# A change to a kernel

A Trainium2 kernel in raw Bass. Each change is traced through the code before it is run; then its result is given, and at the end why.

## The inputs

From the reference program:

~~~python
D_MODEL = 1024
BATCH = 1
SEQ = 256
DEPTH = 1
D_MIX = D_MODEL
D_ATTN = D_MIX // 2
HEAD_DIM_ATTN = 64
N_HEADS_ATTN = D_ATTN // HEAD_DIM_ATTN
D_MLSTM = D_MIX - D_ATTN
HEAD_DIM_MLSTM = 128
N_HEADS_MLSTM = D_MLSTM // HEAD_DIM_MLSTM
IN_SPLITS = (D_ATTN, 2 * D_ATTN, 3 * D_ATTN, 3 * D_ATTN + D_MLSTM, 3 * D_ATTN + 2 * D_MLSTM,
             3 * D_ATTN + 3 * D_MLSTM, 3 * D_ATTN + 3 * D_MLSTM + N_HEADS_MLSTM)
D_IN = 3 * D_ATTN + 3 * D_MLSTM + 2 * N_HEADS_MLSTM
DILATED_BRANCHES = ((128, 1), (512, 4), (2048, 16))
MAX_WINDOW = 2048
Q_BLOCK = 128
CONV_K = 4
MLSTM_CHUNK = 64
N_EXPERTS = 32
TOP_K = 4
D_FF = D_MODEL
SWIGLU_LIMIT = 7.0
SWIGLU_ALPHA = 1.702
EXPERT_BLOCK = 128
EPS = 1e-6
kernel_name = 'hybrid_dilated_attn_mlstm_moe'
_drawn_inputs = setup_inputs
def setup_inputs(seed: int = 0) -> dict:
    key = jax.random.key(seed)
    ks = jax.random.split(key, 20)
    def nrm(k, shape, scale):
        return scale * jax.random.normal(k, shape, jnp.float32)
    L = DEPTH
    return {
        'x': nrm(ks[0], (BATCH, SEQ, D_MODEL), 1.0),
        'norm1_g': 1.0 + nrm(ks[1], (L, D_MODEL), 0.1),
        'w_in': nrm(ks[2], (L, D_MODEL, D_IN), D_MODEL ** -0.5),
        'q_norm_g': 1.0 + nrm(ks[3], (L, HEAD_DIM_ATTN), 0.1),
        'k_norm_g': 1.0 + nrm(ks[4], (L, HEAD_DIM_ATTN), 0.1),
        'conv_w': nrm(ks[5], (L, CONV_K, D_MLSTM), CONV_K ** -0.5),
        'conv_b': nrm(ks[6], (L, D_MLSTM), 0.02),
        'w_mq': nrm(ks[7], (L, N_HEADS_MLSTM, HEAD_DIM_MLSTM, HEAD_DIM_MLSTM), HEAD_DIM_MLSTM ** -0.5),
        'w_mk': nrm(ks[8], (L, N_HEADS_MLSTM, HEAD_DIM_MLSTM, HEAD_DIM_MLSTM), HEAD_DIM_MLSTM ** -0.5),
        'b_igate': nrm(ks[9], (L, N_HEADS_MLSTM), 0.1),
        'b_fgate': jnp.linspace(3.0, 6.0, N_HEADS_MLSTM)[None, :] + nrm(ks[10], (L, N_HEADS_MLSTM), 0.1),
        'mh_norm_g': 1.0 + nrm(ks[11], (L, N_HEADS_MLSTM, HEAD_DIM_MLSTM), 0.1),
        'w_out': nrm(ks[12], (L, D_MIX, D_MODEL), D_MIX ** -0.5),
        'norm2_g': 1.0 + nrm(ks[13], (L, D_MODEL), 0.1),
        'w_router': nrm(ks[14], (L, D_MODEL, N_EXPERTS), D_MODEL ** -0.5),
        'b_router': nrm(ks[15], (L, N_EXPERTS), 0.01),
        'w_gate_up': nrm(ks[16], (L, N_EXPERTS, D_MODEL, 2 * D_FF), D_MODEL ** -0.5),
        'b_gate_up': nrm(ks[17], (L, N_EXPERTS, 2 * D_FF), 0.02),
        'w_down': nrm(ks[18], (L, N_EXPERTS, D_FF, D_MODEL), D_FF ** -0.5),
        'b_down': nrm(ks[19], (L, N_EXPERTS, D_MODEL), 0.02),
    }
def setup_inputs(seed=0):
    import zlib
    import numpy as np
    out = dict(_drawn_inputs(seed))
    spreads = {}
    factors = {'b_igate': 64.0, 'b_gate_up': 5.54, 'b_down': 6.461}
    for name, (base, spread) in spreads.items():
        noise = np.random.default_rng([zlib.crc32(name.encode()), seed]).standard_normal(out[name].shape)
        drawn = base * np.exp(spread * noise) if base else spread * noise
        out[name] = __import__('jax').numpy.asarray(drawn.astype(out[name].dtype))
    for name, factor in factors.items():
        out[name] = (out[name] * factor).astype(out[name].dtype)
    return out
~~~

## The kernel

This version passes the check below. Parts that the changes do not touch are left out, as marked.

~~~python
from contextlib import ExitStack
import numpy as np
import concourse.bass as bass
from concourse import mybir
F32 = mybir.dt.float32
BF16 = mybir.dt.bfloat16
I32 = mybir.dt.int32
U32 = mybir.dt.uint32
ALU = mybir.AluOpType
ACT = mybir.ActivationFunctionType
AX = mybir.AxisListType
P = 128
SEQ = 256
D = 1024
T = SEQ // P
KD = D // P
HALF = D // 2
BANK = 512
HA, DA = 8, 64
HM, DM = 4, 128
TAPS = 4
NE, TOPK = 32, 4
FF = D
CAP = 64
ACC = (2, 3, 4, 5)
TURN = (0, 1, 6, 7)
RUN = 2
DRUN = 4
GUN = KD // RUN
DN = KD // DRUN
KINDS = GUN + DN
PIECES = 12
PIECE = RUN * 2 * FF
LAP = 2
LAPS = 14
LAST = NE - 1 - LAP * LAPS
SINGLE = 5
PAIR_LAPS = 11
FINE = SINGLE + LAP * PAIR_LAPS
HALVES = 2
TINT = (1, 0)
PAIRS = HA // 2
ROUNDS = SEQ // CAP
LIMIT, ALPHA = 7.0, 1.702
EPS = 1e-6
MASKED = -1e30
TAKEN = 1000.0
# ... lines 48 to 54 stand in the diff
COLS_AT = 3 * P
R_G1, R_G2, R_MH, R_CB, R_CW, R_QG, R_KG, R_G2_RUN, R_BI, R_BF, COLS = 0, 8, 16, 20, 24, 40, 41, 42, 50, 51, 52
IN_BLOCKS = (0, HALF, 3 * HALF, 2 * HALF, 4 * HALF, 5 * HALF)
def attention_bias():
    p = np.arange(P)[:, None]
    dist = np.concatenate([p - np.arange(P)[None], p + P - np.arange(SEQ)[None]], 1)
    count = np.zeros(dist.shape)
    for window, dil in ((128, 1), (512, 4), (2048, 16)):
        count += (dist >= 0) & (dist <= window) & (dist % dil == 0)
    slopes = 2.0 ** (-8.0 * np.arange(1, HA + 1) / HA)
    bias = np.where(count > 0, np.log(np.maximum(count, 1)), MASKED)[:, None, :] - slopes[None, :, None] * dist[:, None, :]
    return np.where(count[:, None, :] > 0, bias, MASKED).astype(np.float32)
def tint(n):
    return TINT[(n - 1) % LAP]
LOAD_ORDER = [(n, k) for n in range(NE - 2) for k in range(KINDS)] + [(n, k) for n in (NE - 2, NE - 1) for k in range(GUN)] \
    + [(n, GUN + c) for n in (NE - 2, NE - 1) for c in range(DN)]
TURN_OF = {nk: i for i, nk in enumerate(LOAD_ORDER)}
def piece_of(n, k):
    return TURN_OF[n, k] % PIECES
def by_pairs(n):
    return SINGLE <= n < FINE
IN_HALVES = (0, 1, GUN)
def signals_of(n, k):
    if by_pairs(n):
        return int(k % 2 == 0)
    return 2 if n == HALVES and k in IN_HALVES else 1
def signals_through(n, k):
    s = piece_of(n, k)
    return sum(signals_of(*nk) for i, nk in enumerate(LOAD_ORDER[:TURN_OF[n, k] + 1]) if i % PIECES == s)
# ... lines 84 to 90 stand in the diff
        def sem(name):
            return ctx.enter_context(nc.semaphore(name))
        ring = sb("ring", [P, PIECES * PIECE])
        def gu_half(s):
            return ring[:, s * PIECE:(s + 1) * PIECE].rearrange("p (j n) -> p j n", j=RUN)
        def down_piece(s):
            return ring[:, s * PIECE:(s + 1) * PIECE].rearrange("p (k n) -> p k n", k=DRUN)
        last_piece = ring[:, piece_of(NE - 1, KINDS - 1) * PIECE:(piece_of(NE - 1, KINDS - 1) + 1) * PIECE]
        win = ring[:, 0:4 * PIECE].rearrange("p (b k n) -> p b k n", b=WINS, k=KD)
        wout = [ring[:, s * PIECE:(s + 1) * PIECE].rearrange("p (k n) -> p k n", k=4) for s in (8, 10)]
        half = 4 * PIECE
        place = [half]
        def in_second_half(words):
            at = place[0]
            place[0] += words
            assert place[0] <= 8 * PIECE
            return ring[:, at:at + words]
        PADW = SEQ + TAPS - 1
        qk_n = in_second_half(2 * T * HALF).rearrange("p (s t n) -> p s t n", s=2, t=T)
        conv = in_second_half(HM * SEQ).rearrange("p (h n) -> p h n", h=HM)
        wm = in_second_half(2 * HM * DM).rearrange("p (s h n) -> p s h n", s=2, h=HM)
        wqk = wm[:, 0]
        assert place[0] == half + PIECE
        bias_a = in_second_half(HA * SW).rearrange("p (h n) -> p h n", h=HA)
        v_a = in_second_half(T * HALF).rearrange("p (t n) -> p t n", t=T)
        assert place[0] == half + 2 * PIECE
        qk_t = in_second_half(2 * 4 * SEQ).rearrange("p (s j n) -> p s j n", s=2, j=4)
        qm_t = in_second_half(HM * SEQ).rearrange("p (h n) -> p h n", h=HM)
        xc = in_second_half(HM * SEQ).rearrange("p (h n) -> p h n", h=HM)
        xm = in_second_half(HM * PADW).rearrange("p (h n) -> p h n", h=HM)
        vm = in_second_half(T * HM * (DM + 1)).rearrange("p (t h n) -> p t h n", t=T, h=HM)
        km_t = in_second_half(HM * SEQ).rearrange("p (h n) -> p h n", h=HM)
# ... lines 123 to 129 stand in the diff
        pt_a = attn_tmp[:, 2 * SW:4 * SW].rearrange("p (b n) -> p b n", b=2)
        sq = attn_tmp[:, 0:2 * HALF].rearrange("p (b n) -> p b n", b=2)
        ht = ring[:, 11 * PIECE:11 * PIECE + KD * SEQ].rearrange("p (k n) -> p k n", k=KD)
        mix_flat = ring[:, 11 * PIECE + KD * SEQ:12 * PIECE]
        mix_t = mix_flat.rearrange("p (k n) -> p k n", k=KD)
        rows_i, rows_f, rows_l, rows_b, ones_r = (mix_flat[:, i * SEQ:(i + 1) * SEQ] for i in range(5))
        late = sb("late", [P, 2 * BANK])
        om = late[:, :].rearrange("p (t n) -> p t n", t=T)
        sq_x = late[:, :]
        rr = late[:, 0:T * P].rearrange("p (t n) -> p t n", t=T)
        bdn = late[:, 0:BANK]
        act_t = late[:, 0:BANK]
        y_sb = late[:, BANK:2 * BANK]
        xe_flat = sb("xe_t", [P, BANK])
        xe_t = xe_flat[:, :].rearrange("p (k n) -> p k n", k=KD)
        last_t = xe_flat[:, :]
        slot_i = xe_flat[:, 0:2 * CAP].bitcast(I32)
        expert_i = xe_flat[:, 2 * CAP:2 * CAP + NE].bitcast(I32)
        s_sb = sb("s_sb", [P, len(TINT), SEQ])
        gate_t = s_sb[:, 1, 0:P]
        fold_r = s_sb[:, 1, :].rearrange("p (s h n) -> p s h n", s=2, h=HM)
        bgu = sb("bgu", [P, BANK])
        row_of = sb("row_of", [P, CAP])
        pickg = sb("pickg", [P, T, 2 * CAP])
        pick = sb("pick", [P, T, CAP])
        gate_buf = sb("gate_c", [P, BANK])
        gate_c = gate_buf[:, :]
        wif = gate_buf[:, 0:KD * NE].rearrange("p (k n) -> p k n", k=KD)
        sel = gate_buf[:, KD * NE:KD * NE + P]
        eq, eqg = (gate_buf[:, i * T * TOPK * NE:(i + 1) * T * TOPK * NE].rearrange("p (t j e) -> p t j e", t=T, j=TOPK)
                   for i in range(2))
        part_t = gate_buf[:, T * TOPK * NE:T * TOPK * NE + T * P].rearrange("p (t n) -> p t n", t=T)
        sig_buf = sb("sig_g", [P, BANK])
        sig_g = sig_buf[:, :]
# ... lines 164 to 168 left out
        wr_br = up_buf[:, 0:KD * NE + NE]
        wr = up_buf[:, 0:KD * NE].rearrange("p (k n) -> p k n", k=KD)
        br = up_buf[:, KD * NE:KD * NE + NE]
        eps = sb("eps", [P, 1])
        qkg = sb("qkg", [P, 2])
        ident = sb("ident", [P, P])
        ones = sb("ones", [P, P])
        before = s_sb[:, 0, 0:P]
        slot = sb("slot", [P, 2 * CAP])
        expert_no = sb("expert_no", [P, NE])
        vec = sb("vec", [P, COLS])
        g2_run = vec[:, R_G2_RUN:R_G2_RUN + KD]
        fold = sb("fold", [P, NE])
        ss1 = sb("ss1", [P, T])
        rs1 = sb("rs1", [P, T])
        eps_x = sb("eps_x", [P, T])
        small = pickg[:, :, :].rearrange("p t n -> p (t n)")
        ssqk, rsqk = (small[:, i * 2 * T * HA:(i + 1) * 2 * T * HA].rearrange("p (s t h) -> p s t h", s=2, t=T) for i in range(2))
        mx, nmx, den, rden = (small[:, 64 + i * HA * T:64 + (i + 1) * HA * T].rearrange("p (h t) -> p h t", h=HA) for i in range(4))
        acol = small[:, 128:128 + 2 * T * HM].rearrange("p (s t h) -> p s t h", s=2, t=T)
        em, dm, rm, ssm, rsm = (small[:, 144 + i * T * HM:144 + (i + 1) * T * HM].rearrange("p (t h) -> p t h", t=T) for i in range(5))
        ss2h = sb("ss2h", [P, T, 2])
        ss2 = sb("ss2", [P, T])
        rs2 = sb("rs2", [P, T])
        lg, mask = (sig_buf[:, i * T * NE:(i + 1) * T * NE].rearrange("p (t e) -> p t e", t=T) for i in range(2))
        top_v = sig_buf[:, 2 * T * NE:2 * T * NE + T * 8].rearrange("p (t e) -> p t e", t=T)
        top_i = sb("top_i", [P, T, 8], U32)
        nv0 = sb("nv0", [P, T])
        gate4 = sb("gate4", [P, T, TOPK])
        gsum = sb("gsum", [P, T])
        gate = sb("gate", [P, T, NE])
        pos = sb("pos", [P, T, NE])
        pmax = sb("pmax", [P, 1])
        pm1 = sb("pm1", [1, 1])
# ... lines 203 to 213 stand in the diff
        ld_bdn = sem("ld_bdn")
        ld_piece = [sem(f"ld_piece{s}") for s in range(PIECES)]
        ld_gate_end = {n: sem(f"ld_gate_end_{n}") for n in (NE - 2, NE - 1)}
        ld_end = {(n, c, lo): sem(f"ld_end_{n}_{c}_{lo}") for (n, c), cuts in END_PARTS.items() for lo in cuts[1:]}
        ld_last = [sem(f"ld_last{i}") for i in range(1, len(LAST_PARTS))]
        ld_bgu = sem("ld_bgu")
        pool_step = sem("pool_step")
        consts = sem("consts")
        dve_step = sem("dve_step")
        act_step = sem("act_step")
        x_rs = sem("x_rs")
        x_norm = sem("x_norm")
        rr_ready = sem("rr_ready")
        r_spread = sem("r_spread")
        h_ready = sem("h_ready")
        dve_consts = sem("dve_consts")
        z_q = sem("z_q")
        z_xm = sem("z_xm")
        z_if = sem("z_if")
        z_v = sem("z_v")
        z_fill = sem("z_fill")
        fill_read = sem("fill_read")
        qk_sq = sem("qk_sq")
        qk_ms = sem("qk_ms")
        qk_rs = sem("qk_rs")
        qk_norm = sem("qk_norm")
        qk_turned = sem("qk_turned")
        qk_ready = sem("qk_ready")
        xm_read = sem("xm_read")
        conv_ready = sem("conv_ready")
        conv_sig = sem("conv_sig")
        xc_ready = sem("xc_ready")
        f_neg = sem("f_neg")
        rows_ready = sem("rows_ready")
# ... lines 248 to 319 left out
        slots_ready = sem("slots_ready")
        act_turned = sem("act_turned")
        act_t_ready = sem("act_t_ready")
        d_used = sem("d_used")
        y_spread = sem("y_spread")
        acc_final = sem("acc_final")
        x_final = sem("x_final")
        x_copied = sem("x_copied")
        right_read = sem("right_read")
        left_sum = sem("left_sum")
        half_spread = sem("half_spread")
        stored = sem("stored")
        def overflow(eng):
            eng.wait_ge(flag_ready, 1)
            return eng.value_load(flag[0:1, 0:1], min_val=0, max_val=1)
        block = ctx.enter_context(nc.Block())
        @block.sync
        def _(sp):
            def gu_rows(e, h):
                return w_gate_up[e, h // 2, :, (h % 2) * RUN:(h % 2 + 1) * RUN, :]
            def d_rows(e, c):
                return w_down[e, :, c * DRUN:(c + 1) * DRUN, :]
            def load_gu(e, h, s):
                sp.dma_start(gu_half(s), gu_rows(e, h)).then_inc(ld_piece[s], 16)
            def load_d(e, c, s, cuts=(0,)):
                rows = d_rows(e, c)
                for lo, hi in zip(cuts, cuts[1:] + (DRUN,)):
                    loaded = ld_end[e, c, lo] if lo else ld_piece[s]
                    sp.dma_start(down_piece(s)[:, lo:hi, :], rows[:, lo:hi, :]).then_inc(loaded, 16)
            def load_gu_pair(e, q, s):
                sp.dma_start(ring[:, s * PIECE:(s + 2) * PIECE].rearrange("p (o n) -> p o n", o=1),
                             w_gate_up[e, q].rearrange("p j n -> p (j n)").rearrange("p (o n) -> p o n", o=1))\
                    .then_inc(ld_piece[s], 16)
            def load_d_pair(e, s):
                sp.dma_start(ring[:, s * PIECE:(s + 2) * PIECE].rearrange("p (o n) -> p o n", o=1),
# ... lines 355 to 366 stand in the diff
            sp.dma_start(wif, w_if).then_inc(ld_wif, 16)
# ... lines 368 to 380 stand in the diff
                if b == 2:
                    for i in range(4):
                        sp.dma_start(bgu[i * NE:(i + 1) * NE, :], b_gate_up[0, :, i * BANK:(i + 1) * BANK]).then_inc(ld_bgu, 16)
            sp.wait_ge(qkm, 2)
            load_d(0, 0, 4)
            sp.wait_ge(z_fill, 4)
            load_gu(0, 1, 1)
            sp.wait_ge(mix_a, 4)
            load_d(0, 1, 5)
            sp.wait_ge(m_num, HM)
            load_gu(1, 0, 6)
            load_gu(1, 1, 7)
            sp.wait_ge(half_mixed, 1)
            load_gu(1, 2, 8)
            sp.wait_ge(m_num, HM)
            load_gu(1, 3, 9)
            sp.wait_ge(mix_m, HM)
            for g in range(2 * T):
                sp.dma_start(bdn[g * NE:(g + 1) * NE, :], b_down[0, :, (g % 2) * BANK:(g % 2 + 1) * BANK]).then_inc(ld_bdn, 16)
            sp.wait_ge(mixed, 4)
            load_d(1, 0, 10)
            sp.wait_ge(logit_parts, T)
            load_d(1, 1, 11)
            def free_of(base, n, k):
                at = TURN_OF[n, k] - PIECES
                m, was = LOAD_ORDER[at]
                if was >= GUN:
                    return d_used, DN * base + DN * m + was - GUN + 1
                return gu_used, GUN * base + GUN * m + was + 1
            def next_gu(base, n, pieces=GUN):
                for h in range(pieces):
                    used, count = free_of(base, n, h)
                    sp.wait_ge(used, count)
                    load_gu(n, h, piece_of(n, h))
# ... lines 415 to 427 left out
            def third(base, round_no):
                n = 2
                for h in range(2):
                    s = piece_of(n, h)
                    rows = gu_rows(n, h)
                    sp.wait_ge(gu_row_used, 2 * round_no + h + 1)
                    sp.dma_start(gu_half(s)[:, 0:1, :], rows[:, 0:1, :]).then_inc(ld_piece[s], 16)
                    sp.wait_ge(gu_used, GUN * base + h + 1)
                    sp.dma_start(gu_half(s)[:, 1:RUN, :], rows[:, 1:RUN, :]).then_inc(ld_piece[s], 16)
# ... lines 437 to 440 left out
                rows = d_rows(n, 0)
                sp.wait_ge(d_rows_used, round_no + 1)
                sp.dma_start(down_piece(s)[:, 0:DRUN // 2, :], rows[:, 0:DRUN // 2, :]).then_inc(ld_piece[s], 16)
                sp.wait_ge(d_used, DN * base + 1)
                sp.dma_start(down_piece(s)[:, DRUN // 2:DRUN, :], rows[:, DRUN // 2:DRUN, :]).then_inc(ld_piece[s], 16)
                sp.wait_ge(d_used, DN * base + DN)
                load_d(n, 1, piece_of(n, GUN + 1))
            def weights(base, round_no):
# ... lines 449 to 458 left out
                for n in (NE - 2, NE - 1):
                    next_gu(base, n, GUN - 1)
                    s = piece_of(n, GUN - 1)
                    rows = gu_rows(n, GUN - 1)
                    used, count = free_of(base, n, GUN - 1)
                    sp.wait_ge(used, count)
                    sp.dma_start(gu_half(s)[:, 0:1, :], rows[:, 0:1, :]).then_inc(ld_piece[s], 16)
                    sp.dma_start(gu_half(s)[:, 1:RUN, :], rows[:, 1:RUN, :]).then_inc(ld_gate_end[n], 16)
# ... lines 467 to 469 left out
                rows = d_rows(NE - 1, 1).rearrange("p j n -> p (j n)")
                used, count = free_of(base, NE - 1, KINDS - 1)
                sp.wait_ge(used, count)
                for i, (lo, hi, h) in enumerate(LAST_PARTS):
                    words = slice((h * DRUN + lo) * BANK, (h * DRUN + hi) * BANK)
                    sp.dma_start(last_piece[:, words], rows[:, words]).then_inc(ld_last[i - 1] if i else ld_piece[s], 16)
# ... lines 476 to 518 left out
        def _(act_e):
            act = act_e
            act.dma_start(vec[:, :], vecs).then_inc(ld_vec, 16)
            act.preload_act_table_set("natural_log_exp_and_others")
            def square_z(n):
                act.wait_ge(z_q, n + 1)
# ... lines 525 to 583 left out
            def exp_p(h):
                act.wait_ge(s_max, h + 1)
                for t in range(T):
                    lo, hi = (0, P) if t == 0 else (P, SW)
                    act.activation(p_a[:, h % 2, lo:hi], p_a[:, h % 2, lo:hi], ACT.Exp, bias=nmx[:, h, t:t + 1],
# ... lines 589 to 673 left out
            def gathered_rows(n, dst):
                act.wait_ge(gathered, n + 1)
                act.activation(dst, bank[7][:, :], ACT.Copy).then_inc(xr_ready, 1)
# ... lines 677 to 687 left out
            def turned(n, dst, src):
                act.wait_ge(act_turned, n + 1)
                act.activation(dst, src[:, :], ACT.Copy).then_inc(act_t_ready, 1)
# ... lines 691 to 720 left out
                sigmoid(base + n + 1)
                slots(base + n + 1, tint(n + 1), bank[7])
                turned(base + n + 1, last_t, bank[7])
                down(base + n)
                last_down(base + n + 1, round_no)
            experts(0, 0)
            more = overflow(act)
            with act.If(more > 0):
                with act.Fori(1, ROUNDS) as r:
                    right_down(r)
                    gathered_rows(r * NE, up_c)
                    experts(r * NE, r)
                act.wait_ge(d_used, DN * NE * ROUNDS)
                act.wait_ge(y_spread, NE * ROUNDS)
                act.wait_ge(half_spread, 4 * (ROUNDS - 1) + 2)
            right_down(1)
            t = T - 1
            for h in range(2):
                cols = slice(h * BANK, (h + 1) * BANK)
                act.wait_ge((half_spread, acc_final)[h], 2)
                act.activation(xres[:, t, cols], bank[ACC[2 * t + h]][:, :], ACT.Copy).then_inc(x_copied, 1)
                act.wait_ge(x_copied, h + 1)
                act.dma_start(out[0, t * P:(t + 1) * P, cols], xres[:, t, cols]).then_inc(stored, 16)
        @block.vector
        def _(dve):
            steps = [0]
            def step(ins):
                steps[0] += 1
                ins.then_inc(dve_step, 1)
            def settle():
                dve.wait_ge(dve_step, steps[0])
            dve.memset(eps[:, :], EPS).then_inc(dve_consts, 1)
            dve.wait_ge(consts, 1)
            dve.tensor_reduce(fold[:, :], ident[:, :].rearrange("p (g e) -> p e g", e=NE), AX.X, ALU.add).then_inc(dve_consts, 1)
# ... lines 755 to 762 stand in the diff
            for s in range(2):
                dve.tensor_copy(fold_r[:, s], fold[:, s * HM:(s + 1) * HM].unsqueeze(2).broadcast_to([P, HM, NE])).then_inc(dve_consts, 1)
            def squares_summed(s):
                for t in range(T):
                    dve.wait_ge(qk_sq, 2 * s + t + 1)
                    dve.tensor_reduce(ssqk[:, s, t, :], sq[:, t, :].rearrange("p (h n) -> p h n", h=HA), AX.X,
                                      ALU.add).then_inc(qk_ms, 1)
            squares_summed(0)
            dve.wait_ge(x_rs, T)
            dve.tensor_scalar(eps_x[:, :], ss1[:, :], EPS / D, EPS * EPS, ALU.mult, ALU.add).then_inc(rr_ready, 1)
            for t in range(T):
                dve.tensor_scalar(rr[:, t, :], ones[:, :], rs1[:, t:t + 1], None, ALU.mult).then_inc(rr_ready, 1)
            dve.wait_ge(r_spread, 1)
            for i in range(2):
                dve.tensor_tensor(ht[:, 4 * i:4 * i + 4, :], xg[:, 4 * i:4 * i + 4, :],
                                  bank[5][:, 0:SEQ].unsqueeze(1).broadcast_to([P, 4, SEQ]), ALU.mult).then_inc(h_ready, 1)
            squares_summed(1)
            for s in range(2):
                dve.wait_ge(qk_rs, s + 1)
                for t in range(T):
                    dve.tensor_tensor(qk_n[:, s, t, :].rearrange("p (h n) -> p h n", h=HA),
                                      bank[2 * s + t][:, :].rearrange("p (h n) -> p h n", h=HA),
                                      rsqk[:, s, t, :].unsqueeze(2).broadcast_to([P, HA, DA]),
                                      ALU.mult).then_inc(qk_norm, 1)
            dve.wait_ge(z_if, 1)
            dve.tensor_copy(if_parts, bank[4][:, 0:SEQ]).then_inc(if_copied, 1)
            step(dve.tensor_scalar(qkg[:, 0:1], vec[:, R_QG:R_QG + 1], float(DA) ** -0.5, None, ALU.mult))
            dve.tensor_copy(qkg[:, 1:2], vec[:, R_KG:R_KG + 1]).then_inc(qk_norm, 1)
            dve.wait_ge(if_turned, 1)
            dve.wait_ge(consts, 6)
            step(dve.tensor_scalar(rows_f, bank[4][:, SEQ:2 * SEQ], vec[:, R_BF:R_BF + 1], None, ALU.add))
            step(dve.tensor_scalar(rows_i, bank[4][:, 0:SEQ], vec[:, R_BI:R_BI + 1], None, ALU.add))
            settle()
            dve.scalar_tensor_tensor(out=rows_l, in0=rows_f, scalar=-1.0, in1=rows_f, op0=ALU.mult, op1=ALU.min).then_inc(f_neg, 1)
# ... lines 797 to 823 left out
            def softmax(h):
# ... lines 825 to 829 left out
                for t in range(T):
                    lo, hi = (0, P) if t == 0 else (P, SW)
                    step(dve.tensor_tensor_reduce(out=p_a[:, h % 2, lo:hi], in0=bank[4 + h % 2][:, lo:hi],
                                                  in1=bias_a[:, h, lo:hi], scale=1.0, scalar=MASKED, op0=ALU.add,
# ... lines 834 to 836 left out
            def normalise(h):
# ... lines 838 to 840 left out
                for t in range(T):
                    lo, hi = (0, P) if t == 0 else (P, SW)
                    dve.tensor_scalar(p_a[:, h % 2, lo:hi], p_a[:, h % 2, lo:hi], rden[:, h, t:t + 1], None,
                                      ALU.mult).then_inc(p_ready, 1)
            def decay(h):
                b, at = A_AT[h]
                a_bc = bank[b][:, at:at + SEQ]
# ... lines 848 to 876 left out
            for h in range(HM):
                dve.wait_ge(m_num, HM)
                for t in range(T):
                    at = (h % 2) * SEQ + DM
                    dve.tensor_copy(dm[:, t, h:h + 1], bank[6 * t + h // 2][:, at:at + 1]).then_inc(den_read, 1)
# ... lines 882 to 909 left out
            dve.wait_ge(ld_wr, 16)
# ... lines 911 to 935 left out
            def take_half(t, at):
                return dve.tensor_scalar(pick[:, t, :], slot[:, 0:CAP], at, rs2[:, t:t + 1], ALU.is_equal, ALU.mult)
# ... lines 938 to 956 left out
            def gained(lo=0, hi=2 * RUN):
                return dve.tensor_tensor(xe_t.rearrange("p (c b) n -> p c b n", c=2)[:, :, lo:hi, :],
                                         bank[7][:, :].rearrange("p (b c n) -> p c b n", b=4, c=2)[:, :, lo:hi, :],
                                         g2_run.rearrange("p (c b) -> p c b", c=2)[:, :, lo:hi].unsqueeze(3)
                                         .broadcast_to([P, 2, hi - lo, CAP]), ALU.mult)
# ... lines 962 to 992 left out
                with dve.Fori(0, NE - 1) as e:
                    expert(e, base + e)
                expert(NE - 1, base + NE - 1, last=True)
            def any_left():
                settle()
                dve.tensor_reduce(pmax[:, :], pos[:, :, :], AX.XY, ALU.max).then_inc(gates_ready, 1)
                dve.wait_ge(gates_ready, 2)
                dve.wait_ge(gate_turned, 2)
                step(dve.tensor_reduce(pm1[:, :], bank[ACC[3]][0:1, 0:P], AX.X, ALU.max))
                settle()
                dve.tensor_scalar(flag[:, :], pm1[:, :], TAKEN + CAP, None, ALU.is_ge).then_inc(flag_ready, 1)
            experts(0, any_left)
            more = overflow(dve)
            with dve.If(more > 0):
                with dve.Fori(1, ROUNDS) as r:
                    base = r * NE
                    dve.wait_ge(pickg_ready, base)
                    dve.wait_ge(picked, base + 1)
                    dve.tensor_scalar(pos[:, :, :], pos[:, :, :], -float(CAP), None, ALU.add).then_inc(moved, 1)
                    dve.wait_ge(moved, r)
                    dve.wait_ge(brow_used, base)
                    dve.tensor_copy(row_of[:, :], fold[:, 0:1].broadcast_to([P, CAP]))
                    take(0)
                    experts(base)
                dve.wait_ge(half_spread, 4 * (ROUNDS - 1) + 3)
            for h in range(2):
                dve.wait_ge((half_spread, acc_final)[h], 3)
                xs = xres[:, 0, h * BANK:(h + 1) * BANK]
                dve.tensor_tensor(xs, bank[ACC[h]][:, :], xs, ALU.add).then_inc(x_final, 1)
        @block.tensor
        def _(pe):
            def keep_warm(n):
                for _ in range(n):
                    pe.matmul(bank[1][:, 0:P], ones[:, :], ident[:, :], start=True, stop=True)
            pe.wait_ge(consts, 1)
# ... lines 1028 to 1043 stand in the diff
            for t in range(T):
                mm = pe.matmul(bank[5][:, t * P:(t + 1) * P], rr[:, t, :], ident[:, :], start=True, stop=True)
            mm.then_inc(r_spread, 1)
            project(bank[3], 1, 1, tokens=xg).then_inc(z_q, 1)
            pe.wait_ge(ld_wif, 16)
            pe.wait_ge(h_ready, 2)
            for k in range(KD):
                g = k % 4
                mm = pe.matmul(bank[4][g * NE:(g + 1) * NE, 0:SEQ], wif[:, k, :], ht[:, k, :], start=(k < 4), stop=(k >= 4),
                               skip_group_check=True)
            mm.then_inc(z_if, 1)
            pe.wait_ge(ld_wm, 16)
            for m in range(HM):
                mm = pe.matmul(bank[5][:, m * DM:(m + 1) * DM], wm[:, 0, m, :], wm[:, 1, m, :], start=True, stop=True)
            mm.then_inc(r_spread, 1)
            pe.wait_ge(ld_win[2], 16)
            for i in range(2):
                for c in range(2):
                    m = 2 * i + c
                    for k in range(KD):
                        mm = pe.matmul(bank[6 + i][:, c * SEQ:(c + 1) * SEQ], win[:, 2, k, m * P:(m + 1) * P], ht[:, k, :],
                                       start=(k == 0), stop=(k == KD - 1))
                mm.then_inc(z_xm, 1)
            pe.wait_ge(if_copied, 1)
            pe.wait_ge(dve_consts, 6)
            for s in range(2):
                mm = pe.matmul(bank[4][:, s * SEQ:(s + 1) * SEQ], fold_r[:, s].rearrange("p h n -> p (h n)"), if_parts,
                               start=True, stop=True)
            mm.then_inc(if_turned, 1)
            def turn_qk(s):
                if s == 0:
                    pe.wait_ge(qk_norm, 4)
                else:
                    pe.wait_ge(f_neg, 1)
                    pe.wait_ge(qkm_read, 1)
# ... lines 1079 to 1085 left out
            pe.wait_ge(ld_win[3], 16)
            for t in range(T):
                turn_qk(t)
                project(bank[t], 3, t).then_inc(z_v, 1)
            def score_pair(j):
# ... lines 1091 to 1094 left out
                for t in range(T):
                    lo, hi = (0, P) if t == 0 else (P, SW)
                    for r in range(2):
                        rows = slice(r * DA, (r + 1) * DA)
                        mm = pe.matmul(bank[4 + r][:, lo:hi], qk_t[rows, 0, j, t * P:(t + 1) * P],
                                       qk_t[rows, 1, j, 0:(t + 1) * P], start=True, stop=True)
# ... lines 1101 to 1106 left out
            def attend(j):
# ... lines 1108 to 1113 left out
                dst = bank[2 + j % 2][:, (j // 2) * SEQ:(j // 2 + 1) * SEQ]
                for r in range(2):
                    at = (2 * j + r) * DA
                    pe.matmul(dst[r * DA:(r + 1) * DA, :], v_a[:, 0, at:at + DA], pt_a[:, r, 0:SEQ], start=True, stop=False,
                              skip_group_check=True)
                for r in range(2):
                    at = (2 * j + r) * DA
                    pe.matmul(dst[r * DA:(r + 1) * DA, P:SEQ], v_a[:, 1, at:at + DA], pt_a[:, r, SEQ:SW],
                              start=False, stop=True, skip_group_check=True).then_inc(o_ready, 1)
            def fill(i):
                b, t, q = 4 + i // 8, (i // 4) % 2, i % 4
                if q == 0:
                    if t == 0:
                        pe.wait_ge(ld_win[b], 16)
# ... lines 1128 to 1131 left out
                mm = project(bank[t], b, t, range(2 * q, 2 * q + 2))
# ... lines 1133 to 1142 left out
            def m_sum(h):
# ... lines 1144 to 1146 left out
                at = (h % 2) * SEQ
                g = e_m[:, h, :]
                pe.matmul(bank[h // 2][:, at:at + DM + 1], g[:, 0:P], vm[:, 0, h, :], start=True, stop=True)
                dst = bank[6 + h // 2][:, at:at + DM + 1]
                pe.matmul(dst, g[:, P:SEQ], vm[:, 0, h, :], start=True, stop=False)
                pe.matmul(dst, g[:, SEQ:SW], vm[:, 1, h, :], start=False, stop=True).then_inc(m_num, 1)
# ... lines 1153 to 1163 left out
            for s, rows in ((0, rows_i), (1, rows_l)):
                for t in range(T):
                    at = COLS_AT + (s * T + t) * HM
                    mm = pe.matmul(bank[5][:, at:at + HM], rows[:, t * P:(t + 1) * P], ident[:, 0:P:NE], start=True, stop=True)
            mm.then_inc(cols_turned, 1)
            for j in range(PAIRS):
# ... lines 1170 to 1174 left out
                if j == 0:
                    pe.wait_ge(xm_read, 2)
                    for m in range(HM):
                        rows = slice(m * NE, (m + 1) * NE)
                        mm = pe.matmul(bank[A_AT[m][0]][:, A_AT[m][1]:A_AT[m][1] + SEQ], sel[rows, :], rows_a[rows, :],
# ... lines 1180 to 1197 left out
            def out_half(t, c, ks):
                for k in ks:
                    mm = pe.matmul(bank[ACC[2 * t + c]][:, :], mix_t[:, k, t * P:(t + 1) * P], wout[k // 4][:, k % 4, c * BANK:(c + 1) * BANK],
                                   start=(k == 0), stop=(k == KD - 1))
                return mm
            pe.wait_ge(ld_wout[0], 16)
# ... lines 1204 to 1239 left out
            def biased():
                for i in range(4):
                    h, c = i // 2, i % 2
                    rows = slice(i * NE, (i + 1) * NE)
                    mm = pe.matmul(bank[h][c * CAP:(c + 1) * CAP, :], row_of[rows, :], bgu[rows, :],
# ... lines 1245 to 1253 left out
            pe.wait_ge(ld_wout[1], 16)
# ... lines 1255 to 1280 left out
            def gather_first():
                for t in range(T):
                    pe.wait_ge(picked, t + 1)
                    for q in range(2):
                        for c in range(2):
                            at = c * BANK + q * SEQ
                            mm = pe.matmul(bank[ROWS_AT[q]][c * CAP:(c + 1) * CAP, 0:SEQ], pick[:, t, :], xres[:, t, at:at + SEQ],
# ... lines 1288 to 1297 left out
            def turn_rows(n, src, first=False):
                pe.wait_ge(xr_ready, n + 1)
                runs = src.rearrange("p (q m j) -> p q j m", q=2, j=RUN)
                for b in range(2 * RUN):
                    if first and b == RUN:
# ... lines 1303 to 1346 left out
            def gate_up(base, lap, n, round_no, first=False):
# ... lines 1348 to 1350 left out
                if first:
# ... lines 1352 to 1354 left out
                for k in range(KD):
                    if first and k == RUN:
                        pe.wait_ge(xe_ready, 1)
                    if first and k == 2 * RUN:
# ... lines 1359 to 1365 left out
                    for h in range(2):
                        for c in range(2):
                            at = h * FF + c * BANK
                            mm = pe.matmul(bank[h][c * CAP:(c + 1) * CAP, :], xe_t[:, k, :], w[:, k % RUN, at:at + BANK],
# ... lines 1370 to 1374 left out
            def turn_slots(now, dst):
                pe.wait_ge(pickg_ready, now + 1)
                for t in range(T):
                    mm = pe.transpose(dst[:, t * P:(t + 1) * P], pickg[:, t, :], ident[:, :])
                mm.then_inc(slots_turned, 1)
            def turn_act(now, dst):
# ... lines 1381 to 1383 left out
                for j in range(DRUN):
                    mm = pe.transpose(dst[:, j * P:(j + 1) * P], act_runs[:, j, :], ident[:, :])
                mm.then_inc(act_turned, 1)
            def down(now, lap, n, round_no, turned, dst=bank[6], ks=range(KD)):
                pe.wait_ge(act_t_ready, now + 1)
                for k in ks:
# ... lines 1390 to 1395 left out
                    at = (k % DRUN) * P + (k // DRUN) * CAP
                    for c in range(2):
                        mm = pe.matmul(dst[c * CAP:(c + 1) * CAP, :], turned[:, at:at + CAP], w[:, k % DRUN, c * BANK:(c + 1) * BANK],
# ... lines 1399 to 1403 left out
            def last_product(k, h):
                w = down_piece(piece_of(NE - 1, GUN))
                by_halves = last_piece.rearrange("p (h j n) -> p h j n", h=2, j=DRUN)
                at = (k % DRUN) * P + (k // DRUN) * CAP
                for c in range(2):
# ... lines 1409 to 1412 left out
                    mm = pe.matmul(bank[h][c * CAP:(c + 1) * CAP, 0:SEQ], last_t[:, at:at + CAP], moving,
# ... lines 1414 to 1430 left out
            def last_columns(round_no, h, parts):
                for i in parts:
                    lo, hi, _ = LAST_PARTS[i]
# ... lines 1434 to 1437 left out
                    for j in range(lo, hi):
# ... lines 1439 to 1499 left out
                    expert(base, 0, n, round_no)
                last_two(base, round_no)
            gather_first()
            turn_rows(0, up_c, first=True)
            experts(0, 0, start_sum)
            more = overflow(pe)
            pe.br_cmp(more, 1, "pe_last_spread", "pe_rounds", "IS_LT").branch_hint(ahead_of_branch[0])
            with nc.body("pe_rounds", valid_engines=[pe.engine]):
                with pe.Fori(1, ROUNDS) as r:
                    pe.wait_ge(bank6_read, r * NE + 1)
                    pe.wait_ge(right_read, r)
                    gather(r * NE)
                    tinted(r * NE, 0, 0)
                    turn_rows(r * NE, up_c)
                    experts(r * NE, r)
                pe.wait_ge(bank6_read, ROUNDS * NE + 1)
                pe.wait_ge(right_read, ROUNDS)
                pe.br("pe_last_spread")
            nc.switch_bb("pe_last_spread")
            pe.wait_ge(right_read, 1)
            spread_quarters(1, 0).then_inc(acc_final, 1)
            pe.wait_ge(acc_final, 1)
            spread_quarters(1, 1, acc_final).then_inc(acc_final, 1)
def expert_layout(w_gate_up, w_down):
    gate_up = np.asarray(w_gate_up)[0].reshape(NE, 2, 2, P, RUN, 2 * FF).transpose(0, 1, 3, 2, 4, 5)
    down = np.asarray(w_down)[0].reshape(NE, DN, P, DRUN, D).transpose(0, 2, 1, 3, 4).copy()
    last = down[NE - 1, :, DN - 1].reshape(P, DRUN, 2, BANK).transpose(0, 2, 1, 3)
    down[NE - 1, :, DN - 1] = last.reshape(P, DRUN, D)
    return gate_up.reshape(NE, 2, P, 2 * RUN, 2 * FF), down.reshape(NE, P, DN * DRUN, D)
def columns(given):
    def by_partition(v):
        return v.reshape(-1, P).T
    qg, kg = (np.tile(given[n].reshape(DA), 2)[:, None] for n in ("q_norm_g", "k_norm_g"))
    g2_run = given["norm2_g"].reshape(GUN, P, RUN).transpose(1, 0, 2).reshape(P, KD)
# ... lines 1534 to 1539 stand in the diff
    w_if[:, :, 0:2 * HM] = w_in[:, :, 6 * HALF:6 * HALF + 2 * HM]
# ... lines 1541 to 1549 stand in the diff
            ("w_router", np.concatenate([w_router, np.broadcast_to(given["b_router"].reshape(1, NE), (P, NE))], 1)),
            ("w_gate_up", gate_up),
            ("b_gate_up", given["b_gate_up"]),
            ("w_down", down),
            ("b_down", given["b_down"]),
            ("attn_bias", attention_bias())]
def kernel(**inputs):
    import concourse.bacc as _bacc
    from concourse.bass_utils import run_bass_kernel_spmd as _run
    nc = _bacc.Bacc("TRN2", target_bir_lowering=False, num_devices=1, dynamic_dma_scratch_size=1024)
    arrays, args = {}, []
    given = [(name, np.ascontiguousarray(a)) for name, a in layout({name: np.asarray(a) for name, a in inputs.items()})]
    for name, a in given:
        arrays[f"in_{name}"] = a
        args.append(nc.dram_tensor(f"in_{name}", a.shape, mybir.dt.from_np(a.dtype), kind="ExternalInput").ap())
    args.append(nc.dram_tensor("out", (1, SEQ, D), F32, kind="ExternalOutput").ap())
    layer_kernel(nc, *args)
    r = _run(nc, [arrays], core_ids=[0])
    return r.results[0]["out"]
~~~

## The check

Each version is built for the chip and then run in the instruction-level simulator with its race detector on. The run must end, and the outputs must be finite and agree with the reference within bounds. A version can fail by a data race, a semaphore race, a deadlock, NaN or inf, wrong values, a read of memory that it has not written, or a refusal by the build. The simulator fills memory that was never written with NaN and refuses most reads of bytes that still belong to an earlier tile.

## Change 1, to the kernel above

~~~diff
--- before.py
+++ after.py
@@ -48,7 +48,8 @@
 SW = P + SEQ
 WINS = 4
 WARM = 5
-X_PARTS = ((0, 1), (1, 2), (2, 4), (4, KD))
+FIRST_PARTS = ((0, 1), (1, 2), (2, 4), (4, KD))
+FIRST_RUN = SEQ + HALF
 RANK = (ACC[2], 6)
 ROWS_AT = (7, ACC[3])
 A_AT = ((6, 0), (3, 0), (7, 0), (2, 0))
@@ -84,7 +85,7 @@
 PIECE_SIGNALS = [sum(signals_of(*nk) for i, nk in enumerate(LOAD_ORDER) if i % PIECES == s) for s in range(PIECES)]
 END_PARTS = {(NE - 2, 0): (0, 2), (NE - 2, 1): (0, 2, 3), (NE - 1, 0): (0, 1, 3)}
 LAST_PARTS = ((0, 2, 0), (2, 4, 0), (0, 2, 1), (2, 3, 1), (3, 4, 1))
-def layer_kernel(nc, x, x_t, vecs, w_in, w_if, w_m, w_out, w_router, w_gate_up, b_gate_up, w_down, b_down, attn_bias, out):
+def layer_kernel(nc, x, first, vecs, w_in, w_if, w_m, w_out, w_router, w_gate_up, b_gate_up, w_down, b_down, attn_bias, out):
     with ExitStack() as ctx:
         def sb(name, shape, dt=F32):
             return ctx.enter_context(nc.sbuf_tensor(name, shape, dt))
@@ -123,7 +124,9 @@
         sig_c = km_t
         xres = sb("xres", [P, T, D])
         hn_flat = ring[:, 9 * PIECE:9 * PIECE + T * D]
-        xg = hn_flat.rearrange("p (k n) -> p k n", k=KD)
+        first_flat = ring[:, 5 * PIECE:5 * PIECE + KD * FIRST_RUN]
+        x_win = first_flat.rearrange("p (k n) -> p k n", k=KD)
+        xg, win_0 = x_win[:, :, 0:SEQ], x_win[:, :, SEQ:FIRST_RUN]
         e_m = hn_flat[:, 0:HM * SW].rearrange("p (h n) -> p h n", h=HM)
         attn_tmp = ring[:, 9 * PIECE + T * D:9 * PIECE + T * D + 4 * SW]
         p_a = attn_tmp[:, 0:2 * SW].rearrange("p (b n) -> p b n", b=2)
@@ -203,11 +206,11 @@
         flag = sb("flag", [1, 1], I32)
         bank = [ctx.enter_context(nc.psum_tensor(f"bank{i}", [P, BANK], F32)) for i in range(8)]
         ld_x = [sem(f"ld_x{t}") for t in range(T)]
-        ld_xt = [sem(f"ld_xt{i}") for i in range(len(X_PARTS))]
+        ld_first = [sem(f"ld_first{i}") for i in range(len(FIRST_PARTS))]
         ld_vec = sem("ld_vec")
         ld_wif = sem("ld_wif")
         ld_wr = sem("ld_wr")
-        ld_win = [sem(f"ld_win{b}") for b in range(6)]
+        ld_win = {b: sem(f"ld_win{b}") for b in range(1, 6)}
         ld_bias_a = sem("ld_bias_a")
         ld_wm = sem("ld_wm")
         ld_wout = [sem(f"ld_wout{i}") for i in range(2)]
@@ -355,12 +358,12 @@
                              w_down[e].rearrange("p j n -> p (j n)").rearrange("p (o n) -> p o n", o=1))\
                     .then_inc(ld_piece[s], 16)
             def load_win(b):
-                sp.dma_start(win[:, b % WINS, :, :], w_in[b]).then_inc(ld_win[b], 16)
+                sp.dma_start(win[:, b % WINS, :, :], w_in[b - 1]).then_inc(ld_win[b], 16)
             def load_x(t):
                 sp.dma_start(xres[:, t, :], x[0, t * P:(t + 1) * P, :]).then_inc(ld_x[t], 16)
-            for i, (lo, hi) in enumerate(X_PARTS):
-                sp.dma_start(xg[:, lo:hi, :], x_t[:, lo:hi, :]).then_inc(ld_xt[i], 16)
-                sp.dma_start(win[:, 0, lo:hi, :], w_in[0, :, lo:hi, :]).then_inc(ld_xt[i] if i else ld_win[0], 16)
+            for i, (lo, hi) in enumerate(FIRST_PARTS):
+                rows = first[lo:hi].rearrange("k n -> (k n)").rearrange("(p n) -> p n", p=P)
+                sp.dma_start(first_flat[:, lo * FIRST_RUN:hi * FIRST_RUN], rows).then_inc(ld_first[i], 16)
             load_win(1)
             for t in range(T):
                 load_x(t)
@@ -368,13 +371,14 @@
             load_win(2)
             sp.dma_start(wm, w_m).then_inc(ld_wm, 16)
             load_win(3)
+            sp.dma_start(wr_br, w_router).then_inc(ld_wr, 16)
+            load_win(4)
+            sp.dma_start(wout[0], w_out[0]).then_inc(ld_wout[0], 16)
+            sp.wait_ge(z_q, 4)
+            sp.wait_ge(h_ready, 2)
             sp.dma_start(bias_a, attn_bias).then_inc(ld_bias_a, 16)
-            sp.dma_start(wr_br, w_router).then_inc(ld_wr, 16)
-            for i in range(2):
-                sp.dma_start(wout[i], w_out[i]).then_inc(ld_wout[i], 16)
-            for b in (4, 5):
-                sp.wait_ge(z_q, 2 * (b - WINS) + 2)
-                load_win(b)
+            load_win(5)
+            sp.dma_start(wout[1], w_out[1]).then_inc(ld_wout[1], 16)
             for b, used, n in ((2, z_xm, 2), (3, z_v, 2), (0, z_fill, 2)):
                 sp.wait_ge(used, n)
                 load_gu(0, b, b)
@@ -755,8 +759,8 @@
             dve.wait_ge(dve_consts, 2)
             dve.tensor_copy(row_of[:, :], fold[:, 0:1].broadcast_to([P, CAP])).then_inc(dve_consts, 1)
             dve.wait_ge(ld_vec, 16)
-            for i, (lo, hi) in enumerate(X_PARTS):
-                dve.wait_ge(ld_xt[i], 32 if i else 16)
+            for i, (lo, hi) in enumerate(FIRST_PARTS):
+                dve.wait_ge(ld_first[i], 16)
                 for k in range(lo, hi):
                     dve.tensor_scalar(xg[:, k, :], xg[:, k, :], vec[:, R_G1 + k:R_G1 + k + 1], None, ALU.mult).then_inc(x_norm, 1)
             dve.tensor_copy(sel, fold[:, 0:1].broadcast_to([P, P])).then_inc(dve_consts, 1)
@@ -1028,16 +1032,17 @@
             keep_warm(WARM)
             def project(dst, b, t, ks=range(KD), tokens=ht):
                 for k in ks:
-                    mm = pe.matmul(dst[:, :], tokens[:, k, t * P:(t + 1) * P], win[:, b % WINS, k, :],
+                    mm = pe.matmul(dst[:, :], tokens[:, k, t * P:(t + 1) * P], win[:, b % WINS, k, :] if b else win_0[:, k, :],
                                    start=(k == 0), stop=(k == KD - 1))
                 return mm
-            pe.wait_ge(ld_win[0], 16)
-            for k in range(KD):
-                pe.wait_ge(x_norm, k + 1)
-                for t in range(T):
-                    mm = project(bank[t], 0, t, range(k, k + 1), xg)
-                    if k == KD - 1:
-                        mm.then_inc(z_q, 1)
+            for i, (lo, hi) in enumerate(FIRST_PARTS):
+                pe.wait_ge(ld_first[i], 16)
+                for k in range(lo, hi):
+                    pe.wait_ge(x_norm, k + 1)
+                    for t in range(T):
+                        mm = project(bank[t], 0, t, range(k, k + 1), xg)
+                        if k == KD - 1:
+                            mm.then_inc(z_q, 1)
             pe.wait_ge(ld_win[1], 16)
             project(bank[2], 1, 0, tokens=xg).then_inc(z_q, 1)
             pe.wait_ge(rr_ready, 1 + T)
@@ -1534,6 +1539,9 @@
     bi, bf = (np.repeat(given[n].reshape(HM), NE)[:, None] for n in ("b_igate", "b_fgate"))
     parts = [by_partition(given[n]) for n in ("norm1_g", "norm2_g", "mh_norm_g", "conv_b", "conv_w")]
     return np.concatenate(parts + [qg, kg, g2_run, bi, bf], 1)
+def first_parts(x_t, w_q):
+    rows = np.concatenate([x_t, w_q], 2)
+    return np.concatenate([rows[:, lo:hi].reshape(-1) for lo, hi in FIRST_PARTS]).reshape(KD, P * FIRST_RUN)
 def layout(given):
     w_in = given["w_in"][0].reshape(KD, P, -1).transpose(1, 0, 2)
     w_if = np.zeros((P, KD, NE), np.float32)
@@ -1541,9 +1549,9 @@
     w_router = given["w_router"][0].reshape(KD, P, NE).transpose(1, 0, 2).reshape(P, KD * NE)
     gate_up, down = expert_layout(given["w_gate_up"], given["w_down"])
     return [("x", given["x"]),
-            ("x_t", given["x"][0].T.reshape(KD, P, SEQ).transpose(1, 0, 2)),
+            ("first", first_parts(given["x"][0].T.reshape(KD, P, SEQ).transpose(1, 0, 2), w_in[:, :, 0:HALF])),
             ("vecs", columns(given)),
-            ("w_in", np.stack([w_in[:, :, at:at + HALF] for at in IN_BLOCKS])),
+            ("w_in", np.stack([w_in[:, :, at:at + HALF] for at in IN_BLOCKS[1:]])),
             ("w_if", w_if),
             ("w_m", np.stack([given[n][0].transpose(2, 0, 1) for n in ("w_mq", "w_mk")], 1)),
             ("w_out", given["w_out"][0].reshape(2, 4, P, D).transpose(0, 2, 1, 3)),
~~~

### Trace

1. The hunks, in order.
 - Constants: `X_PARTS` becomes `FIRST_PARTS`; `FIRST_RUN = SEQ + HALF` is new.
 - Signature: `x_t` becomes `first`.
 - SBUF: `xg` moves from ring piece 9 to a view of `first_flat` at piece 5; `win_0` is new.
 - Semaphores: `ld_xt` becomes `ld_first`; `ld_win` becomes a dict over 1 to 5.
 - SP: `load_win` indexes `w_in[b - 1]`; each first part is one DMA; `wr_br`, win 4 and `wout[0]` go early; `bias_a`, win 5 and `wout[1]` go behind `z_q` 4 and `h_ready` 2.
 - DVE: waits on `ld_first[i]` at 16.
 - PE: `project` takes `win_0` for b = 0, and waits per part.
 - Host: `first_parts`, `layout`, and `w_in` of five blocks.

2. Word ranges of the ring. `PIECE` = 2·2·1024 = 4096, and the ring has 49152 words. `first_flat` starts at 5·4096 = 20480 and has 8·768 = 6144 words, ending at 26624. The second half starts at 16384: `qk_n` 16384–18432, `conv` –19456, `wm` –20480, `bias_a` –23552, `v_a` –24576, `qk_t` –26624, `qm_t` from 26624. The new tile therefore shares bytes with exactly `bias_a`, `v_a` and `qk_t`. `wm`, loaded early, ends where it begins, and `qm_t` begins where it ends.

3. Does the host layout agree with the DMA? `rows` is [128, 8, 256] joined with [128, 8, 512], giving [128, 8, 768]. Part (0,1) flattens to 128·768 words at row 0. Part (1,2) starts at 128·768, which is row 1 of the [8, 98304] array. Part (2,4) has 196608 words and starts at row 2; part (4,8) has 393216 words and starts at row 4. On the device, `first[lo:hi]` merged and split by p=128 gives n = (hi-lo)·768 per partition, the order in which `reshape(-1)` laid it down. The destination `lo * FIRST_RUN:hi * FIRST_RUN` has the same width: 768, 768, 1536, 3072. Part 3 ends at 6144. Source and destination shapes and values match.

4. Do the views read those words properly? `x_win[:, k, 0:256]` is x transposed for feature block k, and `[256:768]` is its weight rows. `xg[:, k, t*P:(t+1)*P]` is [128, 128] with unit step; `win_0[:, k, :]` is [128, 512], one bank of fp32 output. DVE's `xg[:, 4*i:4*i+4, :]` has middle step 768 inside the row, with dim 0 still the partition. All operands stay legal SBUF operands.

5. Are `w_in` indices right? The array is `IN_BLOCKS[1:]`; `load_win(1)` reads index 0 = block 1, `load_win(3)` index 2, and `load_win(5)` index 4, the last. Block 0 starts at column 0, which `w_in[:, :, 0:HALF]` supplies. Argument order x, first, vecs, w_in agrees with the list from `layout`.

6. The initial scaling. DVE waits `ld_first[i]` ≥ 16 and one DMA increments each semaphore by 16, so full completion is meant, which is the condition the Trainium skill's DMA page gives for landed data. `ld_vec` is waited for first. PE then waits the same `ld_first[i]` for `win_0` and `x_norm` ≥ k+1 for scaled `xg`. For k = 0 that is part 0; k = 3 part 2; k = 7 part 3 and `x_norm` 8. DVE's writes touch only columns 0 to 255 of each run, disjoint from `win_0`. The final pair for k = 7 lifts `z_q` to 2, as before.

7. Could `load_win(4)` without a wait overwrite live weights? Slot 4 % 4 = 0 is words 0–4096. Block 0 no longer lives there; `project` takes `win_0` when b is 0. Nothing printed writes or reads that slot before block 4. Its later user is `load_gu(0, 0, 0)` behind `z_fill` 2. The removed wait has no reader to protect.

8. `load_win(5)` goes to slot 1, where block 1 is read by `project(bank[2], 1, 0, ...)` and `project(bank[3], 1, 1, ...)`. These raise `z_q` to 3 and 4. SP waits `z_q` 4 first, so both reads are complete. The piece 1 reload is far later.

9. Does the `bias_a` DMA hit words still in use? Its words are 20480–23552, runs 0 to 3 of `x_win`. PE readers are block 0 (`z_q` 2) and block 1 on `xg` (`z_q` 4). DVE readers are the two multiplies into `ht`, each incrementing `h_ready`; DVE's in-place writes precede PE's `x_norm` 8 wait. SP waits for both `z_q` 4 and `h_ready` 2. Every old access is covered.

10. `v_a` and `qk_t` have writers in left-out lines. `v_a` is made from block 3 products, whose `z_v` increments come after `pe.wait_ge(h_ready, 2)` and after the block 1 matmuls in PE order. `qk_t` holds turned q and k: `turn_qk` also stands after those points. The TensorE page says matmuls complete in program order, so a writer that follows either product has all old readers behind it. No earlier printed writer of `v_a` or `qk_t` exists.

11. Does DVE read its own scaled `xg` safely in the `ht` multiply? It waits `r_spread` 1, which PE raises after waiting `x_norm` 8. The wait closes that same-engine read.

12. Can the new SP waits cycle? `z_q` 4 needs `ld_first`, `ld_win[1]` and `r_spread`-side work; `h_ready` 2 needs `x_rs` from `ld_x`, `rr_ready`, and squares of the first two `z_q`. The loads of win 1, x and wif are issued before the wait, as are wm, win 2 and win 3. `bias_a`, win 5 and `wout[1]` are used only later, in scores, fills and the output product. PE reaches `z_q` 4 before waiting on `ld_wif`. No edge returns to SP.

13. Other regions. `wout[0]` at 32768–36864 and `wout[1]` at 40960–45056 touch neither `attn_tmp` (38912–40448) nor `ht` (45056 up). Piece 9 simply has one early tenant less; `e_m` comes later. The piece 5 load waits `mix_a` 4 and piece 6 waits `m_num`, both after the attention input phase. SBUF does not grow; semaphores drop by one. `rows` in the SP body is assigned before use and the helpers have their own. Any use of old names in left-out lines cannot be judged.

14. Weighing: the riskiest new access is the `bias_a` DMA over `xg` and `win_0`, closed by `sp.wait_ge(z_q, 4)` together with `sp.wait_ge(h_ready, 2)`. The early `load_win(4)` is closed by block 0 having left slot 0. No fault follows from the printed lines; the forecast is that the version passes.

Verdict before the run: it passes the check (chance of passing: 90 in 100).

### Result

The version passed the check. It also gave the right result on a Trainium2 chip.

## Why change 1 passed

A near version failed with a data race:

~~~text
RaceCondition: Single-core race (core 0)
WRITE(ring) without proper synchronization with prior op READ(ring) which is DVE instruction #20, but this WRITE is only synchronized with DVE instructions through #19. The current op is SDMA packets on HWDGE queue of SP (qSPDynamicHW) engines 0,1,2,3,4,5,6,7,8,9,10,11,12,13,14,15 (#14 on engine 0).
Prior Instruction I-1146 : DVE TensorTensor wait:S[r_spread]>=1 out=[dt.float32@ring_set+45056:[[49152, 128], [1, 1024]]] in=[dt.float32@ring_set+20480:[[49152, 128], [768, 4], [1, 256]], dt.float32@bank5_set:[[512, 128], [0, 4], [1, 256]]] op=AluOpType.mult  update:S[h_ready]++1
[cut]
~~~

From that version to this one:

~~~diff
--- before.py
+++ after.py
@@ -376,4 +376,5 @@
             sp.dma_start(wout[0], w_out[0]).then_inc(ld_wout[0], 16)
             sp.wait_ge(z_q, 4)
+            sp.wait_ge(h_ready, 2)
             sp.dma_start(bias_a, attn_bias).then_inc(ld_bias_a, 16)
             load_win(5)
~~~

The riskiest spot is the new home of `xg`: `first_flat` covers ring words 20480–26624, and `bias_a` takes 20480–23552 of them. `sp.wait_ge(z_q, 4)` shows that PE has finished block 0 and both block 1 products, but not that DVE has finished its multiplies. DVE's multiplies into `ht` also read `xg`. They start at `r_spread` 1, which PE raises just before `project(bank[3], 1, 1, tokens=xg)`, so `z_q` can reach 4 while they are still reading. `sp.wait_ge(h_ready, 2)` holds the DMA until both multiplies are done.

The near version lacked exactly that line. Its message names a DVE multiply reading `ring_set+20480` with step 768 and writing `ring_set+45056`: the first multiply. The write was ordered only through DVE #19. Counting printed DVE instructions, #19 is the second `rr` write, which PE waits for through `rr_ready`, and #20 is this multiply. The message does not name the DMA; it is likely the `bias_a` load, the first one issued after the wait and one that overlaps those words.

Rule, from the code and message: a DMA over reused words must be ordered after every engine's last reader, by its issuer's own wait or through an engine that has waited for that reader. In the kernel before the change `xg` lay at piece 9, apart from `bias_a`, so the load needed no such wait.

The trace in hindsight. The forecast was right. Step 9 decided it: it lists PE's readers and DVE's readers of `xg` separately and closes them with `z_q` 4 and `h_ready` 2; the near version's message confirms that the second wait is needed. Step 10 rests on left-out writers of `v_a` and `qk_t`, and step 12 on the left-out wait for `ld_bias_a`; step 13 says that old names in left-out lines cannot be judged. The pass settles these for the simulator, and the correct chip result agrees. A recount adds one fact: the second multiply's reads begin at word 23552, where `bias_a` ends, so for that load the first multiply is the one that matters.

To carry over. When a change moves an early buffer onto words that a later DMA fills, list the last reader on each engine and check that the DMA's issuer waits for each one, itself or through an engine that has waited for it; a matmul counter does not cover a Vector read released by an earlier matmul unless PE has waited for that read before the counted matmul.
